# A change to a kernel

A Trainium2 kernel in Tile for eight cores. Each change is traced through the code before it is run; then its result is given, and at the end why.

## The inputs

From the reference program:

~~~python
D_MODEL = 1024
BATCH = 1
SEQ = 512
DEPTH = 1
D_MIX = D_MODEL
D_HG = D_MIX // 2
HG_HEAD_DIM = 128
HG_HEADS = D_HG // HG_HEAD_DIM
D_RG = D_MIX - D_HG
RG_BLOCKS = 8
RG_BLOCK_DIM = D_RG // RG_BLOCKS
RG_CONV_W = 4
RG_CONV_LEFT = RG_CONV_W // 2
RG_C = 8.0
D_FF = 2816
CHUNK = 64
EPS = 1e-6
N_MOD = 9
IN_COLS = 5 * D_HG + 2 * D_RG
kernel_name = "hymba_hgrn2_rglru_macaron_adaln"
~~~

The reference program's inputs, by name, type and shape, before any split over the cores:

~~~text
x: bfloat16 [1, 512, 1024]
c: bfloat16 [1, 1024]
w_ada: bfloat16 [1, 1024, 9216]
b_ada: bfloat16 [1, 9216]
ffn1_norm: bfloat16 [1, 1024]
ffn1_w1: bfloat16 [1, 1024, 2816]
ffn1_w3: bfloat16 [1, 1024, 2816]
ffn1_w2: bfloat16 [1, 2816, 1024]
mix_norm: bfloat16 [1, 1024]
w_in: bfloat16 [1, 1024, 3584]
hg_lb_fwd: bfloat16 [2, 512]
hg_lb_bwd: bfloat16 [2, 512]
hg_out_norm: bfloat16 [1, 128]
rg_conv_w: bfloat16 [1, 4, 512]
rg_conv_b: bfloat16 [1, 512]
rg_wa_fwd: bfloat16 [1, 8, 64, 64]
rg_ba_fwd: bfloat16 [1, 512]
rg_wx_fwd: bfloat16 [1, 8, 64, 64]
rg_bx_fwd: bfloat16 [1, 512]
rg_lam_fwd: bfloat16 [1, 512]
rg_wa_bwd: bfloat16 [1, 8, 64, 64]
rg_ba_bwd: bfloat16 [1, 512]
rg_wx_bwd: bfloat16 [1, 8, 64, 64]
rg_bx_bwd: bfloat16 [1, 512]
rg_lam_bwd: bfloat16 [1, 512]
w_out: bfloat16 [1, 1024, 1024]
ffn2_norm: bfloat16 [1, 1024]
ffn2_w1: bfloat16 [1, 1024, 2816]
ffn2_w3: bfloat16 [1, 1024, 2816]
ffn2_w2: bfloat16 [1, 2816, 1024]
final_norm: bfloat16 [1024]
~~~

## The kernel

This version passes the check below. Parts that the changes do not touch are left out, as marked.

~~~python
import numpy as np
import ml_dtypes
from concourse import mybir
import concourse.bass as bass
F32 = mybir.dt.float32
BF = mybir.dt.bfloat16
U8 = mybir.dt.uint8
AF = mybir.ActivationFunctionType
OP = mybir.AluOpType
ET = mybir.EngineType
G8 = [list(range(8))]
EPS = 1e-6
W8 = ("core_a", "core_b", "hbm")
NPBF = ml_dtypes.bfloat16
LV = 7
LNEXP = "natural_log_exp_and_others"
EXPTH = "exp_and_others"
SILUSET = "silu_and_others"
def input_shard_spec():
    s = {
        "x": (None, W8, None), "c": (None, W8), "w_ada": (None, W8, None),
        "ffn1_w1": (None, None, W8), "ffn1_w3": (None, None, W8), "ffn1_w2": (None, W8, None),
# ... lines 23 to 32 left out
def _tables():
    i = np.arange(128)
    u, t = i[:, None], i[None, :]
    X = u ^ t
    fl, ms = [], []
    s64, t64 = (i % 64)[:, None], np.arange(64)[None, :]
    X64 = s64 ^ t64
    for d in (0, 1):
# ... lines 41 to 56 left out
        for lv in range(LV - 1):
            m = 1 << lv
            strict = (s64 < t64) if d == 0 else (s64 > t64)
            mk.append((X64 >= m) & (X64 < 2 * m) & strict)
        mk.append(np.broadcast_to((i < 64)[:, None] if d == 0 else (i >= 64)[:, None], (128, 64)))
        ms.append(np.concatenate([c.astype(np.uint8) for c in mk], 1))
    return np.stack(fl).astype(NPBF), np.stack(ms)
def _static():
    i = np.arange(128)
    ident = (i[:, None] == i[None, :]).astype(np.float32)
    dup = ((i[:, None] % 64) == (i[None, :] % 64)).astype(np.float32)
    return np.concatenate([ident, dup, np.ones((128, 128), np.float32)], 1).astype(NPBF)
def kernel(tc, ins, outs):
    with tc.manual_schedule(engines={ET.Activation, ET.PE, ET.DVE, ET.SP, ET.Pool}):
        _body(tc, ins, outs)
def _body(tc, ins, outs):
    nc = tc.nc
    V, S, P, T, Q = nc.vector, nc.scalar, nc.gpsimd, nc.tensor, nc.sync
# ... lines 75 to 80 left out
    with (
        tc.sbuf_pool(name="sb", bufs=1) as sb,
        tc.sbuf_pool(name="wk", bufs=2) as wk,
        tc.psum_pool(name="psp", bufs=3) as psp,
        tc.psum_pool(name="pse", bufs=2) as pse,
        tc.psum_pool(name="pss", bufs=2) as pss_,
        tc.psum_pool(name="ps1", bufs=1) as ps1,
    ):
        ring = [0]
        def psum(name="p", dt=F32, shape=(128, 512), pool=None):
            if pool is None:
                pool = (psp, pse, pss_, psp, pse, pss_, psp)[ring[0] % 7]
                ring[0] += 1
            return pool.tile(list(shape), dt, name=name, tag="p")
        def warm(n, rhs, pool=None):
            d = psum("pw", pool=pool) if pool else ps1.tile([128, 512], F32, name="po")
            for _ in range(n):
                T.matmul(d[:], lhsT=rhs[:, 0:128], rhs=rhs, start=True, stop=True)
        kp = lambda ap: ap.rearrange("(k p) c -> p k c", p=128)
        rows = lambda ap: ap.rearrange("(j p) -> j p", p=128)
        zer = sb.tile([128, 512], BF, name="zer")
        st1 = sb.tile([32, 128], BF, name="st1")
        st2 = sb.tile([128, 128], BF, name="st2")
# ... lines 104 to 106 left out
        stat = sb.tile([128, 384], BF, name="stat")
        ident, dup, ones = stat[:, 0:128], stat[:, 128:256], stat[:, 256:384]
        xo = sb.tile([64, 1024], BF, name="xo")
        stc = sb.tile([1, 128], BF, name="stc")
        S.dma_start(out=stat[:], in_=stat_d[:, :])
        Q.dma_start(out=xo[:], in_=ins["x"][0])
        wadaA = sb.tile([128, 2048], BF, name="wadaA", tag="wg")
        Q.dma_start(out=wadaA[:], in_=ins["w_ada"][0, :, 0:2048])
        w1, w3, w2 = [None, None], [None, None], [None, None]
        def load_ffn(n, gate=None):
            f = "ffn%d_" % (n + 1)
            w1[n] = sb.tile([128, 8, 352], BF, name=f + "w1", tag="w1")
            w3[n] = sb.tile([128, 8, 352], BF, name=f + "w3", tag="w3")
            w2[n] = sb.tile([128, 3, 1024], BF, name=f + "w2", tag="w2")
# ... lines 121 to 123 left out
            r1, r3 = kp(ins[f + "w1"][0]), kp(ins[f + "w3"][0])
            for k in (slice(0, 1), slice(1, 3), slice(3, 4), slice(4, 8)) if n == 0 else (slice(0, 4), slice(4, 8)):
                if n == 0 and k.start == 3:
                    yield
# ... lines 128 to 137 left out
        def gate_load(eng, i, j):
            nm = "rg_%s_%s" % (("ba", "bx", "lam")[j], ("fwd", "bwd")[i])
            eng.dma_start(out=st2[37 + j:38 + j, 64 * i:64 * i + 64], in_=ins[nm][0:1, :])
        mhalf = sb.tile([128, 1], F32, name="mhalf")
        epst = sb.tile([128, 2], F32, name="epst")
        P.memset(mhalf[:], -0.5)
        P.memset(epst[:, 0:1], EPS)
        P.memset(epst[:, 1:2], 1e-18)
        P.dma_start(out=stc[:], in_=ins["c"][0:1, :])
        evA_ = sb.tile([128, 8, 16], F32, name="meA")
        xT = sb.tile([128, 8, 8, 64], BF, name="xT", tag="fe")
        with tc.collective(replica_groups=G8, shared_outs=[evA_[:], xT[:]], sems=5, stream="m") as cc:
# ... lines 150 to 156 left out
            def mods_mm(w, a, b, name, recv=True):
                n = b - a
                pm = psum("pm" + name)
                for j in range(n):
                    T.matmul(pm[:, j:j + 1], lhsT=w[:, (a + j) * 128:(a + j + 1) * 128], rhs=cs[:], start=True, stop=True)
                mine = sb.tile([128, n], F32, name="mm" + name)
                V.tensor_copy(mine[:], pm[:, 0:n])
                return mine, sb.tile([128, 8, n], F32, name="me" + name) if recv else None
            def mods_sum(m, ev, bias):
                V.tensor_reduce(m, ev[:].rearrange("p r j -> p j r"), mybir.AxisListType.X, OP.add)
                V.tensor_tensor(m, m, bias, OP.add)
            ssq = sb.tile([64, 2], F32, name="ssq")
            mse = sb.tile([64, 1], F32, name="mse")
            rst = sb.tile([64, 1], F32, name="rst")
            dg = sb.tile([64, 64], BF, name="dg")
            xnT = sb.tile([128, 8, 64], BF, name="xnT")
            S.preload_act_table_set(SILUSET)
            warm(8, zer[:])
            scr = wk.tile([64, 1024], BF, name="scr", tag="za")
# ... lines 176 to 179 left out
            V.scalar_tensor_tensor(mse[:], ssq[:, 0:1], 1024.0 * EPS, ssq[:, 1:2], OP.add, OP.add)
            P.tensor_tensor(rst[:], mse[:], mhalf[0:64, 0:1], OP.pow)
            P.dma_start(out=st2[24:32, :], in_=rows(ins["final_norm"]))
            P.dma_start(out=st2[32:33, :], in_=ins["hg_out_norm"][0:1, :])
            pst = psum("pstc", BF, (128, 1))
            T.transpose(pst[:], stc[:], ident[0:1, 0:1])
            cs = sb.tile([128, 1], BF, name="cs")
            S.activation(cs[:], pst[:], AF.Silu)
            V.tensor_scalar(dg[:], ident[0:64, 0:64], rst[:], 32.0, OP.mult, OP.mult)
            mineA, _ = mods_mm(wadaA, 0, 16, "a", False)
            px = [psum("px%d" % i, F32, (128, 256)) for i in range(2)]
            for k in range(8):
                T.matmul(px[k // 4][:, k % 4 * 64:k % 4 * 64 + 64], lhsT=xo[:, k * 128:(k + 1) * 128], rhs=dg[:], start=True, stop=True)
            p1 = psum("pst1", BF, (128, 32))
            T.transpose(p1[:], st1[:], ident[0:32, 0:32])
            v1 = sb.tile([128, 24], F32, name="v1")
            flx = xnT[:].rearrange("p d t -> p (d t)")
# ... lines 197 to 210 left out
        ga1 = sb.tile([128, 8], F32, name="ga1")
        evA = sb.tile([128, 16], F32, name="evA")
        mods_sum(evA[:], evA_, v1[:, 0:16])
        V.scalar_tensor_tensor(ga1[:], evA[:, 8:16], 1.0, v1[:, 16:24], OP.add, OP.mult)
        wa = sb.tile([128, 128], BF, name="wa")
        wx = sb.tile([128, 128], BF, name="wx")
        rxp = sb.tile([128, 516], BF, name="rxp")
        Vv = sb.tile([128, 4, 128], BF, name="Vv")
        V0 = sb.tile([128, 4, 128], BF, name="V0")
        V1 = sb.tile([128, 4, 128], BF, name="V1")
        f3 = sb.tile([128, 3, 512], BF, name="f3")
        Sin = sb.tile([128, 4, 128], BF, name="Sin")
# ... lines 223 to 228 left out
        wadaB = sb.tile([128, 3072], BF, name="wadaB", tag="wbig")
# ... lines 230 to 237 left out
        win = sb.tile([128, 8, 512], BF, name="win")
        winr = kp(ins["w_in"][0])
        Q.dma_start(out=win[:, :, 0:128], in_=winr[:, :, bass.ds(head * 128, 128)])
        tabs = sb.tile([128, ntab], BF, name="tabs")
        Q.dma_start(out=tabs[:], in_=tabs_d.rearrange("d p c -> p d c")[:, bass.ds(dr, 1), :].rearrange("p d c -> p (d c)"))
        msk = sb.tile([128, 8, 64], U8, name="msk")
# ... lines 244 to 247 left out
        wadaC = sb.tile([128, 4096], BF, name="wadaC", tag="hev2")
        def loads2(mine):
            V.tensor_copy(wadaC[0:1, 0:1], mine)
            Q.dma_start(out=wadaC[:], in_=ins["w_ada"][0, :, 5120:9216])
            Q.dma_start(out=win[:, :, 128:256], in_=winr[:, :, bass.ds(dr * 512 + head * 128 + 512, 128)])
            Q.dma_start(out=win[:, :, 384:448], in_=winr[:, :, bass.ds(pid * 64 + 3072 - dr * 512, 64)])
            Q.dma_start(out=win[:, :, 448:512], in_=winr[:, :, bass.ds(pid * 64 + 2560 + dr * 512, 64)])
        h1 = sb.tile([128, 8, 512], BF, name="h1", tag="hev")
        for k in range(8):
            xk = xT[:, k].rearrange("p r t -> p (r t)")
            if k % 3 == 1:
                S.activation(h1[:, k, :], xk, AF.Identity, scale=ga1[:, k:k + 1], bias=evA[:, k:k + 1])
            else:
                V.tensor_scalar(h1[:, k, :], xk, ga1[:, k:k + 1], evA[:, k:k + 1], OP.mult, OP.add)
        vdr = V.partition_id() % 2
        pdr = P.partition_id() % 2
        MT = [(0, 128), (128, 128), (256, 96)]
        PC = [(0, 2), (2, 4), (4, 6), (6, 7), (7, 8)]
        def ffn_up(n, rhs, ksplit, mid):
            hid = sb.tile([128, 3, 512], BF, name="hid%d" % n, tag="hid")
            acc = [(psum("pa"), psum("pb")) for _ in MT]
            def mm(mi, which, k):
                m0, mw = MT[mi]
                w = (w1, w3)[which][n]
                T.matmul(acc[mi][which][0:mw, :], lhsT=w[:, k, m0:m0 + mw], rhs=rhs(k), start=(k == 0), stop=(k == 7))
# ... lines 273 to 276 left out
            for mi, (m0, mw) in enumerate(MT):
# ... lines 278 to 281 left out
                sl = wk.tile([128, 512], BF, name="sl")
# ... lines 283 to 287 left out
        def residual(xold, sums, gate, ga, name, send, lag=2, filler=None, defer=None):
            xnew = sb.tile([128, 8, 64], F32, name="x" + name, tag="xres" + name[-1])
            xg = sb.tile([128, 8, 64], BF, name="xg" + name, tag="xg")
            sq = wk.tile([128, 8, 64], BF, name="sq")
            rr = sb.tile([128, 1, 64], BF, name="rr" + name)
            pss = ps1.tile([128, 64], F32, name="po")
            def ss(a, b):
                for d in range(a, b):
                    T.matmul(pss[:], lhsT=ones, rhs=sq[:, d, :], start=(d == 0), stop=(d == 7))
            late = []
            for a, b, pr in sums:
                if len(late) >= lag:
                    ss(*late.pop(0))
                late.append((a, b))
                if gate is None:
                    V.tensor_tensor(xnew[:, a:b, :], pr[:].rearrange("p (d t) -> p d t", t=64), xold[:, a:b, :], OP.add)
                else:
                    for d in range(a, b):
                        V.scalar_tensor_tensor(xnew[:, d, :], pr[:, (d - a) * 64:(d - a + 1) * 64], gate[:, d:d + 1],
                                               xold[:, d, :], OP.mult, OP.add)
                S.activation(sq[:, a:b], xnew[:, a:b, :], AF.Square)
                V.tensor_tensor(xg[:, a:b, :], xnew[:, a:b, :], ga[:, a:b].unsqueeze(2).broadcast_to([128, b - a, 64]), OP.mult)
                send(xg, a, b)
            def end():
# ... lines 312 to 315 left out
                ms = wk.tile([128, 64], F32, name="ms")
                S.activation(ms[:], pss[:], AF.Ln, scale=1.0 / 1024, bias=epst[:, 0:1])
                S.activation(rr[:, 0, :], ms[:], AF.Exp, scale=-0.5)
                send(rr, None, None)
                if filler:
                    sg_ = sb.tile([1, 1, 64], BF, name="sg_")
                    S.activation(sg_[:, 0, :], ms[0:1, :], AF.Exp, scale=0.5)
                    send(sg_, "rms", None)
                    filler[2]()
            if defer is not None:
                defer.append(end)
            else:
                end()
            return xnew, xg, rr
        class Gather:
            def __init__(self, name, pieces, tag):
                self.ev = sb.tile([128, 8, 8, 64], BF, name="hev" + name, tag=tag)
                self.er = sb.tile([128, 1, 8, 64], BF, name="her" + name)
                self.eg = sb.tile([1, 1, 8, 64], BF, name="heg" + name)
                self.pieces, self.incs = pieces, []
                self.outs = [self.ev[:], self.er[:], self.eg[:]]
                self.n = len(pieces) + 2
            def start(self, cc, sems):
                self.cc, self.sems = cc, sems
            def send(self, t, a, b):
                dst = self.er[:] if a is None else self.eg[:] if a == "rms" else self.ev[:, a:b]
                src = t[:] if b is None else t[:, a:b, :]
                inc = self.cc.remote_dma_broadcast_einops(dst, src, remote_sem=self.sems[len(self.incs)],
                                                          repeat="R p d t -> S p d R t")
                self.incs.append((inc, dst))
            @property
            def hv(self):
                return self.ev[:].rearrange("p d r t -> p d (r t)")
            def finish(self, part=slice(None)):
                for s_, (inc, dst) in list(zip(self.sems, self.incs))[part]:
                    self.cc.wait_inc(s_, inc, acquire=[dst])
                f = lambda ap: ap.rearrange("p d r t -> p d (r t)")
                return f(self.ev[:]), f(self.er[:])
        evC = sb.tile([128, 8, 32], F32, name="evC")
        def ffn_out(n, hid, xold, gate, ga, name, before, filler, gat):
            before()
            rcv = [sb.tile([128, 8, b - a, 64], BF, name="yrcv%d" % a, tag="yrcv%d" % a) for a, b in PC]
            snd = [sb.tile([128, b - a, 512], BF, name="ysnd%d" % a, tag="ysnd%d" % a) for a, b in PC]
            with tc.collective(replica_groups=G8, shared_outs=[r[:] for r in rcv] + gat.outs + [evC[:]], sems=len(PC) + gat.n + 1, stream="y") as cc:
                incs = []
                pys = {}
                gat.start(cc, cc.sems[len(PC):])
                def mm(dt, k):
                    if dt not in pys:
                        pys[dt] = psum("py")
                    mw = MT[k][1]
                    T.matmul(pys[dt][:], lhsT=w2[n][0:mw, k, dt * 128:(dt + 1) * 128], rhs=hid[0:mw, k, :],
                             start=(k == 0), stop=(k == 2))
# ... lines 369 to 371 left out
                for q, (a, b) in enumerate(PC):
                    for dt in range(a, b):
                        for k in range(2 if dt < 3 else 0, 3):
                            mm(dt, k)
                        py, to, sc_ = pys[dt], snd[q][:, dt - a, :], gate[:, dt:dt + 1]
                        if dt in (2, 4, 6, 7):
                            S.activation(to, py[:], AF.Copy, scale=sc_)
                        else:
                            V.tensor_scalar(to, py[:], sc_, None, OP.mult)
                    incs.append(cc.remote_dma_broadcast_einops(rcv[q][:], snd[q][:], remote_sem=cc.sems[q],
                                                               rearrange="R p d (S t) -> S p R d t"))
                    if q == 2:
                        mine, _ = mods_mm(wadaC, 0, 32, "c", False)
                        incC = cc.remote_dma_broadcast_einops(evC[:], mine[:], remote_sem=cc.sems[-1], repeat="R p f -> S p R f")
                for q in range(len(PC)):
                    cc.wait_inc(cc.sems[q], incs[q], acquire=[rcv[q][:]])
                cc.wait_inc(cc.sems[-1], incC, acquire=[evC[:]])
                def sums():
                    for q, (a, b) in enumerate(PC):
                        pr = psum("pr", F32, (128, (b - a) * 64), pool=pss_)
                        if q >= 2:
                            filler[0](q - 2)
                        for r in range(8):
                            T.matmul(pr[:], lhsT=ident, rhs=rcv[q][:, r].rearrange("p d t -> p (d t)"), start=(r == 0), stop=(r == 7))
                        yield a, b, pr
                xnew, xg, rr = residual(xold, sums(), None, ga, name, gat.send, filler=filler)
                return (xnew, xg, rr) + gat.finish(slice(1, None))
        def ffn_final(n, hv, rsb, bias, after, xold, gate, ga):
            hid = sb.tile([128, 3, 2, 256], BF, name="hid%d" % n, tag="hid")
            snd = [sb.tile([128, 8, 4, 32], BF, name="zsnd%d" % i, tag="ysnd%d" % (2 * i) if i < 3 else "zsnd3") for i in range(4)]
            rcv = [sb.tile([128, 8, 4, 32], BF, name="zrcv%d" % i, tag="yrcv%d" % (2 * i) if i < 3 else "zrcv3") for i in range(4)]
            fin = [sb.tile([128, 256], BF, name="fin%d" % s_) for s_ in range(2)]
            fe2 = sb.tile([128, 2, 8, 256], BF, name="fe2", tag="fe")
            fe = [fe2[:, s_] for s_ in range(2)]
            fr = sb.tile([128, 8, 1], F32, name="fr")
            rs = [sb.tile([128, 1], F32, name="rsf%d" % s_) for s_ in range(2)]
            xn = sb.tile([128, 4, 4, 32], F32, name="xn", tag="xn")
            xf = [sb.tile([128, 2, 32, 4], BF, name="xf%d" % s_) for s_ in range(2)]
            sq = [sb.tile([128, 2, 4, 32, 4], BF, name="sqf%d" % s_) for s_ in range(2)]
            half = lambda ap, s_: ap.rearrange("p (r s t) -> p s r t", s=2, t=32)[:, s_]
            xo_ = xold[:].rearrange("p (q c) (s t) -> p c s q t", c=2, s=2)
            gao = ga.rearrange("p (q c) -> p c q", c=2)
            acc, pys = {}, {}
            def up(s_, mi, which, ks):
                if (s_, mi, which) not in acc:
                    acc[s_, mi, which] = psum("pu", F32, (128, 256))
                m0, mw = MT[mi]
                w = (w1, w3)[which][n]
                for k in ks:
                    T.matmul(acc[s_, mi, which][0:mw, :], lhsT=w[:, k, m0:m0 + mw], rhs=half(hv[:, k, :], s_),
                             start=(k == 0), stop=(k == 7))
            def glu(s_, mi):
                mw = MT[mi][1]
                pa, pb = acc[s_, mi, 0], acc[s_, mi, 1]
                r_ = half(rsb, s_)[0:mw]
                v = lambda ap: ap.rearrange("p (r t) -> p r t", t=32)
                sl = wk.tile([128, 256], BF, name="sl")
                za = wk.tile([128, 256], F32, name="za", tag="za")
                zb = wk.tile([128, 256], BF, name="zb")
                V.tensor_tensor(v(za[0:mw]), v(pa[0:mw, :]), r_, OP.mult)
                S.activation(sl[0:mw], za[0:mw], AF.Silu, bias=bias[0:mw, mi:mi + 1])
                V.tensor_tensor(v(zb[0:mw]), v(pb[0:mw, :]), r_, OP.mult)
                V.scalar_tensor_tensor(hid[0:mw, mi, s_], zb[0:mw], bias[0:mw, 3 + mi:4 + mi], sl[0:mw], OP.add, OP.mult)
            for k in range(4):
                for mi in range(3):
                    for which in range(2):
                        up(0, mi, which, (k,))
                if k == 1:
                    after()
            for mi in range(3):
                for which in range(2):
                    up(0, mi, which, range(4, 8))
                glu(0, mi)
            for which in range(2):
                up(1, 0, which, range(8))
            glu(1, 0)
            yield
            with tc.collective(replica_groups=G8, shared_outs=[t[:] for t in rcv] + [fr[:]] + fe, sems=9, stream="y") as cc:
                incs, sems = {}, list(cc.sems)
                def bcast(key, dst, src, **kw):
                    sem = sems[len(incs)]
                    incs[key] = (sem, cc.remote_dma_broadcast_einops(dst, src, remote_sem=sem, **kw), dst)
                def arrive(*keys):
                    for key in keys:
                        sem, inc, dst = incs[key]
                        cc.wait_inc(sem, inc, acquire=[dst])
                def mm(s_, dt, k):
                    if (s_, dt) not in pys:
                        pys[s_, dt] = psum("py", F32, (128, 256))
                    mw = MT[k][1]
                    T.matmul(pys[s_, dt][:], lhsT=w2[n][0:mw, k, dt * 128:(dt + 1) * 128], rhs=hid[0:mw, k, s_],
                             start=(k == 0), stop=(k == 2))
                def down(i, pre):
                    s_, c = i // 2, i % 2
                    for q in range(4):
                        dt = q * 2 + c
                        for k in range(2 if q < pre else 0, 3):
                            mm(s_, dt, k)
                        to, pi = snd[i][:, :, q, :], pys[s_, dt][:].rearrange("p (r t) -> p r t", t=32)
                        if (q != 2 if i == 2 else q % 2):
                            S.activation(to, pi, AF.Copy, scale=gate[:, dt:dt + 1])
                        else:
                            V.tensor_scalar(to, pi, gate[:, dt:dt + 1], None, OP.mult)
                    bcast("y%d" % i, rcv[i][:], snd[i][:], rearrange="R p S q t -> S p R q t")
                def total(i):
                    s_, c = i // 2, i % 2
                    pr = psum("pr", F32, (128, 128), pool=pss_)
                    for r in range(8):
                        T.matmul(pr[:], lhsT=ident, rhs=rcv[i][:, r].rearrange("p q t -> p (q t)"), start=(r == 0), stop=(r == 7))
                    x_ = xn[:, i]
                    V.tensor_tensor(x_, pr[:].rearrange("p (q t) -> p q t", t=32), xo_[:, c, s_], OP.add)
                    V.tensor_tensor(xf[s_][:, c].rearrange("p t q -> p q t"), x_, gao[:, c].unsqueeze(2).broadcast_to([128, 4, 32]), OP.mult)
                def square(i):
                    s_, c = i // 2, i % 2
                    S.activation(sq[s_][:, c], xn[:, i].unsqueeze(3).broadcast_to([128, 4, 32, 4]), AF.Square)
                def turn(i):
                    pt = psum("pfin", BF, (128, 128), pool=psp)
                    T.transpose(pt[:], xf[i // 2][:, i % 2].rearrange("p t q -> p (t q)"), ident)
                    return pt
                def spread(i, pt):
                    s_, cs_ = i // 2, slice(i % 2 * 128, i % 2 * 128 + 128)
                    if s_ == 0:
                        S.activation(fin[s_][:, cs_], pt[:], AF.Copy, scale=rs[0][:])
                    else:
                        V.tensor_copy(fin[s_][:, cs_], pt[:])
                    bcast("f%d" % i, fe[s_][:, :, cs_], fin[s_][:, cs_], repeat="R p f -> S p R f")
                def norm(s_):
                    ps_ = psum("pq_", F32, (128, 1), pool=pse)
                    for c in range(2):
                        for q in range(4):
                            T.matmul(ps_[:], lhsT=sq[s_][:, c, q].rearrange("p t e -> p (t e)"), rhs=ones[:, 0:1],
                                     start=(c == 0 and q == 0), stop=(c == 1 and q == 3))
                    ms = wk.tile([128, 1], F32, name="ms1")
                    S.activation(ms[:], ps_[:], AF.Identity, scale=1.0 / 1024, bias=epst[:, 0:1])
                    P.tensor_tensor(rs[s_][:], ms[:], mhalf[:], OP.pow)
                ov = out[0].rearrange("(r s t) (q f) -> s (t q) r f", s=2, t=32, q=4)
                def store(s_, groups):
                    for r0, r1 in groups:
                        for r in range(r0, r1):
                            if s_ == 0:
                                pass
                            elif r % 4 != 3:
                                V.tensor_scalar(fe[s_][:, r, :], fe[s_][:, r, :], fr[:, r, :], None, OP.mult)
                            else:
                                S.activation(fe[s_][:, r, :], fe[s_][:, r, :], AF.Copy, scale=fr[:, r, :])
                        Q.dma_start(out=ov[s_][:, r0:r1, :], in_=fe[s_][:, r0:r1, :])
                down(0, 0)
                down(1, 0)
                up(1, 1, 0, range(8))
                arrive("y0", "y1")
                total(0)
                square(0)
                up(1, 1, 1, range(8))
                total(1)
                square(1)
                glu(1, 1)
                up(1, 2, 0, range(8))
                pt0, pt1 = turn(0), turn(1)
                norm(0)
                up(1, 2, 1, range(8))
                glu(1, 2)
                spread(0, pt0)
                spread(1, pt1)
                for dt in (0, 2, 4, 6):
                    mm(1, dt, 0)
                    mm(1, dt, 1)
                down(2, 4)
                down(3, 0)
                arrive("f0", "f1", "y2", "y3")
                store(0, ((0, 2), (2, 4), (4, 6), (6, 8)))
                total(2)
                square(2)
                total(3)
                square(3)
                spread(2, turn(2))
                spread(3, turn(3))
                norm(1)
                bcast("r1", fr[:], rs[1][:], repeat="R p f -> S p R f")
                arrive("f2", "f3", "r1")
                store(1, ((0, 2), (2, 8)))
        v2 = sb.tile([128, 120], F32, name="v2")
        xcur = sb.tile([128, 8, 64], F32, name="x0T", tag="xres0")
        hb = sb.tile([128, 2], F32, name="hb")
        gnh = sb.tile([128, 1], F32, name="gnh")
        lbd = sb.tile([128, 2], F32, name="lbd")
        cdiag = sb.tile([128, 4, 128], BF, name="cdiag")
        tb = lambda i, n=1: tabs[:, i * 128:(i + n) * 128]
        def mid():
            pxo = psum("pxo", BF, (128, 512))
            for k in range(8):
                T.transpose(pxo[:, k * 64:(k + 1) * 64], xo[:, k * 128:(k + 1) * 128], ident[0:64, 0:64])
            V.tensor_copy(xcur[:].rearrange("p d t -> p (d t)"), pxo[:])
            p2 = psum("pst2", BF, (128, 128))
            T.transpose(p2[:], st2[:], ident)
            V.tensor_copy(v2[:], p2[:, 0:120])
            V.tensor_scalar(hb[:], v2[:, 37:39], 0.5, None, OP.mult)
            V.tensor_scalar(gnh[:], v2[:, 32:33], 0.5, None, OP.mult)
            V.tensor_tensor(lbd[:], v2[:, 33:36:2], v2[:, 34:37:2], OP.subtract)
        mb1 = []
        def mid0():
            mine, ev = mods_mm(wadaB, 0, 24, "b")
            with tc.collective(replica_groups=G8, shared_outs=[ev[:]], sems=1, stream="mb") as cc:
                inc = cc.remote_dma_broadcast_einops(ev[:], mine[:], remote_sem=cc.sems[0], repeat="R p f -> S p R f")
                cc.wait_inc(cc.sems[0], inc, acquire=[ev[:]])
            mb1.append(ev)
            loads2(mine[0:1, 0:1])
        hid = ffn_up(0, lambda k: h1[:, k, :], 4, (mid0, mid))
        nlam = sb.tile([128, 1], F32, name="nlam")
        S.activation(nlam[:], v2[:, 39:40], AF.Softplus, scale=-1.0)
        S.preload_act_table_set(LNEXP)
        lbe_ = sb.tile([128, 2], F32, name="lbe_")
        S.activation(lbe_[:], lbd[:], AF.Exp)
        lbs = sb.tile([128, 2], F32, name="lbs")
        lb = sb.tile([128, 1], F32, name="lb")
        c2 = sb.tile([128, 2], F32, name="c2")
        nc4 = sb.tile([128, 1], F32, name="nc4")
        hsn = sb.tile([128, 2], F32, name="hsn")
        gm = sb.tile([128, 4, 8], F32, name="gm")
        rxm = sb.tile([128, 1], F32, name="rxm")
        cwm = sb.tile([128, 4], F32, name="cwm")
        evB = sb.tile([128, 56], F32, name="evB")
        def before_sums():
            mods_sum(evB[:, 0:24], mb1[0], v2[:, 64:88])
            V.tensor_scalar(gm[:, 3, :], evB[:, 0:8], 0.5, None, OP.mult)
            V.scalar_tensor_tensor(gm[:, 0, :], evB[:, 16:24], 1.0, v2[:, 8:16], OP.add, OP.mult)
            V.tensor_copy(sh23[:, 0, :], evB[:, 8:16])
        def params():
            V.tensor_scalar(lbe_[:], lbe_[:], 1.0, None, OP.add)
            V.reciprocal(lbs[:], lbe_[:])
            V.tensor_copy(lb[:], lbs[:, bass.ds(vdr, 1)])
            V.tensor_scalar(c2[:, 0:1], lb[:], -0.5, 0.5, OP.mult, OP.add)
            V.tensor_scalar(c2[:, 1:2], lb[:], -0.25, 0.25, OP.mult, OP.add)
            V.tensor_scalar(nc4[:], lb[:], 0.25, -0.25, OP.mult, OP.add)
            V.tensor_copy(rxm[:], tabs[:, 1408:1409])
            V.tensor_scalar(cwm[:], v2[:, 40:44], rxm[:], None, OP.mult)
            for j in range(4):
                V.tensor_scalar(cdiag[:, j, :], dup, cwm[:, j:j + 1], None, OP.mult)
        def params2():
            V.tensor_scalar(hsn[:, 0:1], nlam[:, 0:1], -4.0, None, OP.mult)
            V.tensor_scalar(hsn[:, 1:2], nlam[:, 0:1], 4.0, None, OP.mult)
        def params3():
            for h in (4, 2, 1):
                P.tensor_tensor(evC[:, 0:h], evC[:, 0:h], evC[:, h:2 * h], OP.add)
            P.tensor_tensor(evB[:, 24:56], evC[:, 0], v2[:, 88:120], OP.add)
            P.tensor_scalar(gm[:, 1, :], evB[:, 40:48], 1.0, None, OP.add)
            P.tensor_tensor(gm[:, 1, :], gm[:, 1, :], v2[:, 16:24], OP.mult)
            P.tensor_scalar(gm[:, 2, :], evB[:, 48:56], 0.5, None, OP.mult)
            P.tensor_copy(sh23[:, 1, :], evB[:, 32:40])
        sh23 = sb.tile([128, 2, 8], BF, name="sh23")
        brow = sb.tile([1, 128], BF, name="brow")
        fb = sb.tile([128, 3], F32, name="fb")
        pfb = [None]
        PJ = [("pf", 128), ("prg", 384), ("pq", 0)]
        def shift_mm(i):
            if pfb[0] is None:
                pfb[0] = psum("pfb", F32, (128, 3), pool=pse)
            c0 = PJ[i][1]
            for k in range(8):
                T.matmul(pfb[0][:, i:i + 1], lhsT=win[:, k, c0:c0 + 128], rhs=sh23[:, 0, k:k + 1], start=(k == 0), stop=(k == 7))
        pjs = {}
        def pj(i, k):
            nm, c0 = PJ[i]
            if i not in pjs:
                pjs[i] = psum(nm, pool=psp)
            T.matmul(pjs[i][:], lhsT=win[:, k, c0:c0 + 128], rhs=g2.hv[:, k, :], start=(k == 0), stop=(k == 7))
        def early():
            g2.finish(slice(0, 1))
            for i in range(3):
                pj(i, 0)
        def late_ops():
            V.tensor_scalar(fb[:, 0:1], pfb[0][:, 0:1], 0.5, None, OP.mult)
            V.tensor_copy(fb[:, 1:3], pfb[0][:, 1:3])
            params()
            params2()
            params3()
        g2 = Gather("2", PC, "hev")
        xcur, xg, rr, hv, er = ffn_out(0, hid, xcur, gm[:, 3, :], gm[:, 0, :], "1", before_sums, (shift_mm, early, late_ops), g2)
        RS = er[:, 0, :]
        SG = g2.eg[:].rearrange("p d r t -> p (d r t)")
        S.preload_act_table_set(EXPTH)
        ho = sb.tile([128, 8, 64], BF, name="ho")
        P.tensor_tensor(ho[:], xg[:], rr[:, 0:1, :].broadcast_to([128, 8, 64]), OP.mult)
        P.tensor_tensor(ho[:], ho[:], sh23[:, 0, :].unsqueeze(2).broadcast_to([128, 8, 64]), OP.add)
        wout = sb.tile([128, 8, 1024], BF, name="wout", tag="wbig")
        def proj(c0, name):
            pp = psum(name)
            for k in range(8):
                T.matmul(pp[:], lhsT=win[:, k, c0:c0 + 128], rhs=hv[:, k, :], start=(k == 0), stop=(k == 7))
            return pp
        flat = lambda t: t[:].rearrange("p c v -> p (c v)")
        osnd = [sb.tile([128, 512], BF, name="osnd%d" % i) for i in range(2)]
        rc = [sb.tile([128, 8, 64], BF, name="orcv%d" % i) for i in range(2)]
        g3 = Gather("3", [(0, 1), (1, 2), (2, 4), (4, 6), (6, 8)], "hev2")
        with tc.collective(replica_groups=G8, shared_outs=[r[:] for r in rc] + g3.outs, sems=2 + g3.n, stream="o") as cc:
            incs = {}
            g3.start(cc, cc.sems[2:])
            def send(i):
                incs[i] = cc.remote_dma_broadcast_einops(rc[i][:], osnd[i][:], remote_sem=cc.sems[i],
                                                         rearrange="R p (S t) -> S p R t")
            def expo(lv):
                pe = psum("pe", pool=pse)
                for c in range(4):
                    T.matmul(pe[:, c * 128:(c + 1) * 128], lhsT=lg[:, c, :], rhs=tb(lv), start=True, stop=True)
                E = sb.tile([128, 512], BF, name="E%d" % lv)
                S.activation(E[:], pe[:], AF.Exp)
                return E
            def scores(get_k, get_q, cross):
                pS = psum("pS", F32, (128, 256), pool=pss_)
                for c in range(4):
                    for h in range(2):
                        g = 1 - h if cross else h
                        ks = slice(c * 128 + h * 64, c * 128 + h * 64 + 64)
                        qs = slice(c * 128 + g * 64, c * 128 + g * 64 + 64)
                        T.matmul(pS[h * 64:(h + 1) * 64, c * 64:(c + 1) * 64], lhsT=get_k[:, ks], rhs=get_q[:, qs],
                                 start=True, stop=True)
                return pS
            mb = lambda i: msk[:, i, :].unsqueeze(1).broadcast_to([128, 4, 64])
            p3 = lambda p: p[:].rearrange("p (c t) -> p c t", t=64)
            qk = sb.tile([128, 3, 512], BF, name="qk")
            qT, kT = qk[:, 0, :], qk[:, 1, :]
            A = sb.tile([128, 2, 4, 64], BF, name="A")
            EE, MM, SS = {}, {}, {}
            def mk(lv, eng=V, dr_=None):
                m = 1 << lv
                MM[lv] = sb.tile([128, 512], BF, name="M%d" % lv)
                win2 = lambda t: t[:].rearrange("p a t -> p (a t)")[:, bass.ds((1 - (vdr if dr_ is None else dr_)) * 512, 1024)]
                for h in range(2):
                    v = lambda t: t.rearrange("p (b h i) -> p b h i", h=2, i=m)[:, :, h, :]
                    half = slice(h * 512, (h + 1) * 512)
                    e = EE[lv][:] if lv else win2(f3)[:, half]
                    eng.tensor_tensor(v(MM[lv][:]), v(e), v(win2(qk)[:, half]), OP.mult)
            def sc(lv):
                SS[lv] = scores(MM[lv], MM[lv], lv == 6)
            def put(lv):
                if lv == 6:
                    V.tensor_tensor(A[:, 1], p3(SS[lv]), mb(7), OP.mult)
                else:
                    V.copy_predicated(A[:, 0], mb(lv + 1), p3(SS[lv]))
            for k in range(1, 8):
# ... lines 711 to 716 left out
            zf = sb.tile([128, 512], F32, name="zf", tag="t1")
            V.tensor_tensor(zf[:], pf[:], RS, OP.mult)
            fth = sb.tile([128, 512], F32, name="fth", tag="t2")
            S.activation(fth[:], zf[:], AF.Tanh, scale=0.5, bias=fb[:, 0:1])
            wg = sb.tile([128, 8, 512], BF, name="wg", tag="wg")
            for w in (win[:, :, 256:384], wg, wout):
# ... lines 723 to 728 left out
            for _ in loads2_:
                pass
            S.preload_act_table_set(LNEXP)
            f1 = sb.tile([128, 512], F32, name="f1", tag="t3")
            V.tensor_scalar(f1[:], fth[:], 1.0, 1e-18, OP.add, OP.max)
            lgT = sb.tile([128, 512], BF, name="lgT")
            S.activation(lgT[:], f1[:], AF.Ln, scale=c2[:, 0:1], bias=lb[:])
            S.preload_act_table_set(EXPTH)
            P.tensor_scalar(f3[:, 0, :], f1[:], c2[:, 0:1], lb[:], OP.mult, OP.add)
            P.tensor_copy(f3[:, 2, :], f3[:, 0, :])
            zr = sb.tile([128, 512], BF, name="zr")
# ... lines 740 to 742 left out
            gx2 = sb.tile([128, 512], F32, name="gx2")
# ... lines 744 to 746 left out
            P.tensor_tensor(gx2[:], gx2[:], gx, OP.mult)
            plg = psum("plg", BF, (128, 512), pool=psp)
            for j in range(4):
                T.transpose(plg[:, j * 128:(j + 1) * 128], lgT[:, j * 128:(j + 1) * 128], ident)
            lg = sb.tile([128, 4, 128], BF, name="lg")
            V.tensor_copy(flat(lg), plg[:])
            zq = sb.tile([128, 512], BF, name="zq")
            V.tensor_tensor(zq[:], pq[:], RS, OP.mult)
            V.tensor_scalar(zq[:], zq[:], fb[:, 2:3], None, OP.add)
            V.tensor_tensor(kT, kT, RS, OP.mult)
            pc = psum("pc", pool=psp)
            for j in range(4):
                T.matmul(pc[:], lhsT=cdiag[:, j, :], rhs=rxp[:, j:j + 512], start=(j == 0), stop=(j == 3))
            xc = sb.tile([128, 512], BF, name="xc")
            S.activation(xc[0:64, :], pc[0:64, :], AF.Identity, bias=v2[0:64, 44:45])
            S.activation(xc[64:128, ::-1], pc[64:128, :], AF.Identity, bias=v2[64:128, 44:45])
            qth = sb.tile([128, 512], BF, name="qth")
            S.activation(qth[:], zq[:], AF.Tanh, scale=0.5)
            EE[6] = expo(6)
            pbv = psum("pbv", F32, (1, 128), pool=pss_)
            for k in range(8):
                T.matmul(pbv[:], lhsT=sh23[:, 0, k:k + 1], rhs=win[:, k, 256:384], start=(k == 0), stop=(k == 7))
            V.tensor_copy(brow[:], pbv[:])
            pR = psum("pR", pool=pss_)
            T.matmul(pR[:], lhsT=tb(8), rhs=flat(lg), start=True, stop=True)
            pv = ps1.tile([128, 512], F32, name="po")
            def values(c):
                for k in range(8):
                    T.matmul(pv[:, c * 128:(c + 1) * 128], lhsT=hv[:, k, c * 128:(c + 1) * 128], rhs=win[:, k, 256:384],
                             start=(k == 0), stop=False)
                T.matmul(pv[:, c * 128:(c + 1) * 128], lhsT=SG[:, c * 128:(c + 1) * 128], rhs=brow[:], start=False, stop=True)
            V.scalar_tensor_tensor(qk[:, 0, :], qth[:], 1.0, zq[:], OP.add, OP.mult)
            V.tensor_copy(qk[:, 2, :], qk[:, 0, :])
            mk(0, P, pdr)
            pr_ = psum("pr_", pool=psp)
            T.matmul(pr_[:], lhsT=wa[:], rhs=xc[:], start=True, stop=True)
            pi_ = psum("pi_", pool=psp)
            T.matmul(pi_[:], lhsT=wx[:], rhs=xc[:], start=True, stop=True)
            tr = sb.tile([128, 512], F32, name="tr", tag="t2")
            S.activation(tr[:], pr_[:], AF.Tanh, scale=0.5, bias=hb[:, 0:1])
            ti = sb.tile([128, 512], BF, name="ti")
            S.activation(ti[:], pi_[:], AF.Tanh, scale=0.5, bias=hb[:, 1:2])
            eR = sb.tile([128, 512], BF, name="eR")
            S.activation(eR[:], pR[:], AF.Exp)
            values(0)
            mk(6)
            S0 = scores(kT, qT, False)
            V.tensor_tensor(A[:, 0], p3(S0), mb(0), OP.mult)
            EE[5] = expo(5)
            pk = psum("pk", BF, (128, 512), pool=psp)
            for j in range(4):
                T.transpose(pk[:, j * 128:(j + 1) * 128], kT[:, j * 128:(j + 1) * 128], ident)
            sc(6)
            values(1)
            put(6)
            kh = sb.tile([128, 4, 128], BF, name="kh")
            V.tensor_tensor(flat(kh), eR[:], pk[:], OP.mult)
            gth = sb.tile([128, 512], F32, name="gth", tag="t1")
            S.activation(gth[:], gx2[:], AF.Tanh, scale=0.7978845608028654)
            gel = sb.tile([128, 512], BF, name="gel")
            aa = sb.tile([128, 512], F32, name="aa", tag="t3")
            S.activation(aa[:], tr[:], AF.Exp, scale=hsn[:, 0:1], bias=hsn[:, 0:1])
            a2 = sb.tile([128, 512], F32, name="a2")
            P.tensor_tensor(a2[:], aa[:], aa[:], OP.mult)
# ... lines 811 to 815 left out
            ix = sb.tile([128, 512], BF, name="ix")
# ... lines 817 to 823 left out
            EE[3] = expo(3)
            pgo = psum("pgo", F32, (128, 256), pool=psp)
            for h in range(4):
                for k in range(8):
# ... lines 828 to 830 left out
            th_ = sb.tile([128, 512], F32, name="th_")
            S.activation(th_[:], tr[:], AF.Tanh, scale=hsn[:, 1:2], bias=hsn[:, 1:2])
            gth2 = sb.tile([128, 256], F32, name="gth2")
            S.activation(gth2[:], pgo[:], AF.Tanh, scale=0.5)
            S.preload_act_table_set(LNEXP)
            pU = psum("pU", pool=psp)
            for c in range(4):
                T.matmul(pU[:, c * 128:(c + 1) * 128], lhsT=kh[:, c, :], rhs=Vv[:, c, :], start=True, stop=True)
            pU3 = pU[:].rearrange("p (c v) -> p c v", v=128)
            pD = ps1.tile([128, 4], F32, name="po")
# ... lines 841 to 843 left out
            D = sb.tile([128, 4], F32, name="D")
            S.activation(D[:], pD[:], AF.Exp)
            ppys = [pdr * (3 - 2 * i) + i for i in range(4)]
            phys = [vdr * (3 - 2 * i) + i for i in range(4)]
            Sst = sb.tile([128, 3, 128], F32, name="Sst")
# ... lines 849 to 851 left out
            EE[2] = expo(2)
            warm(3, zer[:], pse)
            S.activation(a2[:], a2[:], AF.Ln, scale=0.25, bias=epst[:, 1:2])
            sq_ = sb.tile([128, 512], BF, name="sq_")
            S.activation(sq_[:], a2[:], AF.Exp, scale=0.5)
            P.tensor_scalar(gth[:], gth[:], 1.0, None, OP.add)
            V.tensor_copy(Sst[:, 0:1, :], pU3[:, bass.ds(phys[0], 1), :])
# ... lines 859 to 866 left out
            EC = expo(7)
# ... lines 868 to 871 left out
            uu = sb.tile([128, 512], BF, name="uu")
# ... lines 873 to 878 left out
            hh = sb.tile([128, 512], BF, name="hh")
            V.tensor_tensor_scan(hh[:], aa[:], uu[:], 0.0, OP.mult, OP.add)
            ph = psum("ph", pool=psp)
            T.matmul(ph[:], lhsT=tb(9), rhs=hh[:], start=True, stop=False)
            T.matmul(ph[:], lhsT=tb(10), rhs=hh[:, ::-1], start=False, stop=True)
            Qh = sb.tile([128, 512], BF, name="Qh")
# ... lines 885 to 888 left out
            sg = sb.tile([128, 4, 64], F32, name="sg")
            V.scalar_tensor_tensor(sg[:].rearrange("p h t -> p (h t)"), gth2[:], 1.0, pgo[:], OP.add, OP.mult)
            r5 = [r[:].rearrange("p (h e) t -> p h e t", e=2) for r in rc]
            om = sb.tile([128, 2, 4, 64], BF, name="om")
            po = ps1.tile([128, 512], F32, name="po")
            for c in range(4):
                c0 = c * 128
                t0, t1 = slice(c0, c0 + 64), slice(c0 + 64, c0 + 128)
                T.matmul(po[:, c0:c0 + 128], lhsT=Sin[:, c, :], rhs=Qh[:, c0:c0 + 128], start=True, stop=False)
                T.matmul(po[:, t0], lhsT=V0[:, c, :], rhs=A[:, 0, c, :], start=False, stop=False)
                T.matmul(po[:, t0], lhsT=V1[:, c, :], rhs=A[:, 1, c, :], start=False, stop=False)
                T.matmul(po[:, t1], lhsT=V1[:, c, :], rhs=A[:, 0, c, :], start=False, stop=False)
                T.matmul(po[:, t1], lhsT=V0[:, c, :], rhs=A[:, 1, c, :], start=False, stop=True)
            S.copy(osnd[0][:], po[:])
            send(0)
            pb3 = psum("pb3", F32, (128, 6), pool=psp)
            def shift3(w):
                for mi, (m0, mw) in enumerate(MT):
                    for k in range(8):
                        T.matmul(pb3[0:mw, w * 3 + mi:w * 3 + mi + 1], lhsT=(w1, w3)[w][1][:, k, m0:m0 + mw], rhs=sh23[:, 1, k:k + 1],
                                 start=(k == 0), stop=(k == 7))
            shift3(0)
            shift3(1)
            b3 = sb.tile([128, 6], F32, name="b3")
# ... lines 913 to 921 left out
            so = sb.tile([128, 4, 64], BF, name="so")
# ... lines 923 to 927 left out
            def wo(dt, half):
                for k in range(half * 4, half * 4 + 4):
                    r_ = og[:, k, :] if k < 4 else om[:, 1, k - 4, :]
                    T.matmul(pyo[dt // 2][:, dt % 2 * 64:dt % 2 * 64 + 64], lhsT=wout[:, k, dt * 128:(dt + 1) * 128], rhs=r_,
                             start=False, stop=(dt % 2 == 1 and half == 0 and k == 3))
            for dt in range(5):
                wo(dt, 1)
            pso = psum("pso", F32, (128, 256), pool=psp)
            T.matmul(pso[:], lhsT=ones, rhs=so[:].rearrange("p h t -> p (h t)"), start=True, stop=True)
            for dt in range(5, 8):
                wo(dt, 1)
            mo = sb.tile([128, 256], F32, name="mo")
            S.activation(mo[:], pso[:], AF.Ln, scale=1.0 / 128, bias=epst[:, 0:1])
            ro = sb.tile([128, 256], F32, name="ro")
            S.activation(ro[:], mo[:], AF.Exp, scale=-0.5)
            og = sb.tile([128, 4, 64], BF, name="og")
            V.tensor_tensor(og[:], sg[:], ro[:].rearrange("p (h t) -> p h t", t=64), OP.mult)
            warm(3, zer[:], psp)
            after = []
            def mix_sums():
                for q in range(4):
                    wo(2 * q, 0)
                    wo(2 * q + 1, 0)
                    if q == 0:
                        yield 0, 1, pyo[0][:, 0:64]
                        yield 1, 2, pyo[0][:, 64:128]
                    else:
                        yield 2 * q, 2 * q + 2, pyo[q]
            xcur, _, _ = residual(xcur, mix_sums(), evB[:, 24:32], gm[:, 1, :], "2", g3.send, lag=6, defer=after)
            warm(3, zer[:], psp)
            hv3, _ = g3.finish(slice(0, 5))
            def rest():
                after[0]()
                S.preload_act_table_set(SILUSET)
                g3.finish(slice(5, 6))
            last = ffn_final(1, hv3, g3.er[:, 0].rearrange("p r t -> p (r t)"), b3, rest, xcur, gm[:, 2, :], v2[:, 24:32])
# ... lines 964 to 967 left out
~~~

## The check

Each version is built for the chip and then run in the instruction-level simulator with its race detector on. The run must end, and the outputs must be finite and agree with the reference within bounds. A version can fail by a data race, a semaphore race, a deadlock, NaN or inf, wrong values, a read of memory that it has not written, or a refusal by the build. The simulator fills memory that was never written with NaN and refuses most reads of bytes that still belong to an earlier tile. Tile gives a tile its slot at its first write; tiles of one tag take their slots in the order in which the code first writes them, while other ready work may be reordered; a deadlock over slots is found when the kernel is built.

## Change 1, to the kernel above

~~~diff
--- before.py
+++ after.py
@@ -475,35 +475,51 @@
                     bcast("y%d" % i, rcv[i][:], snd[i][:], rearrange="R p S q t -> S p R q t")
                 def total(i):
                     s_, c = i // 2, i % 2
-                    pr = psum("pr", F32, (128, 128), pool=pss_)
-                    for r in range(8):
-                        T.matmul(pr[:], lhsT=ident, rhs=rcv[i][:, r].rearrange("p q t -> p (q t)"), start=(r == 0), stop=(r == 7))
+                    if s_ == 0:
+                        rv = rcv[i][:].rearrange("p r q t -> p r (q t)")
+                        a4 = sb.tile([128, 4, 128], F32, name="a4_%d" % i, tag="t%d" % (i + 1))
+                        P.tensor_tensor(a4[:], rv[:, 0:4], rv[:, 4:8], OP.add)
+                        P.tensor_tensor(a4[:, 0:2], a4[:, 0:2], a4[:, 2:4], OP.add)
+                        P.tensor_tensor(a4[:, 0], a4[:, 0], a4[:, 1], OP.add)
+                        pr = a4[:, 0]
+                    else:
+                        pr = psum("pr", F32, (128, 128), pool=pss_)
+                        for r in range(8):
+                            T.matmul(pr[:], lhsT=ident, rhs=rcv[i][:, r].rearrange("p q t -> p (q t)"), start=(r == 0), stop=(r == 7))
+                        pr = pr[:]
                     x_ = xn[:, i]
-                    V.tensor_tensor(x_, pr[:].rearrange("p (q t) -> p q t", t=32), xo_[:, c, s_], OP.add)
+                    V.tensor_tensor(x_, pr.rearrange("p (q t) -> p q t", t=32), xo_[:, c, s_], OP.add)
                     V.tensor_tensor(xf[s_][:, c].rearrange("p t q -> p q t"), x_, gao[:, c].unsqueeze(2).broadcast_to([128, 4, 32]), OP.mult)
                 def square(i):
                     s_, c = i // 2, i % 2
                     S.activation(sq[s_][:, c], xn[:, i].unsqueeze(3).broadcast_to([128, 4, 32, 4]), AF.Square)
+                ptf = [None]
                 def turn(i):
-                    pt = psum("pfin", BF, (128, 128), pool=psp)
-                    T.transpose(pt[:], xf[i // 2][:, i % 2].rearrange("p t q -> p (t q)"), ident)
+                    if i != 1:
+                        ptf[0] = psum("pfin", BF, (128, 2, 128), pool=psp)
+                    pt = ptf[0][:, i % 2 if i < 2 else 0]
+                    T.transpose(pt, xf[i // 2][:, i % 2].rearrange("p t q -> p (t q)"), ident)
                     return pt
                 def spread(i, pt):
                     s_, cs_ = i // 2, slice(i % 2 * 128, i % 2 * 128 + 128)
                     if s_ == 0:
-                        S.activation(fin[s_][:, cs_], pt[:], AF.Copy, scale=rs[0][:])
+                        S.activation(fin[s_][:, cs_], pt, AF.Copy, scale=rs[0][:])
                     else:
-                        V.tensor_copy(fin[s_][:, cs_], pt[:])
+                        V.tensor_copy(fin[s_][:, cs_], pt)
                     bcast("f%d" % i, fe[s_][:, :, cs_], fin[s_][:, cs_], repeat="R p f -> S p R f")
                 def norm(s_):
-                    ps_ = psum("pq_", F32, (128, 1), pool=pse)
+                    ps_ = ps1.tile([128, 1], F32, name="po")
                     for c in range(2):
                         for q in range(4):
                             T.matmul(ps_[:], lhsT=sq[s_][:, c, q].rearrange("p t e -> p (t e)"), rhs=ones[:, 0:1],
                                      start=(c == 0 and q == 0), stop=(c == 1 and q == 3))
                     ms = wk.tile([128, 1], F32, name="ms1")
-                    S.activation(ms[:], ps_[:], AF.Identity, scale=1.0 / 1024, bias=epst[:, 0:1])
-                    P.tensor_tensor(rs[s_][:], ms[:], mhalf[:], OP.pow)
+                    if s_ == 0:
+                        S.activation(ms[:], ps_[:], AF.Identity, scale=1.0 / 1024, bias=epst[:, 0:1])
+                        P.tensor_tensor(rs[s_][:], ms[:], mhalf[:], OP.pow)
+                    else:
+                        S.activation(ms[:], ps_[:], AF.Ln, scale=1.0 / 1024, bias=epst[:, 0:1])
+                        S.activation(rs[s_][:], ms[:], AF.Exp, scale=-0.5)
                 ov = out[0].rearrange("(r s t) (q f) -> s (t q) r f", s=2, t=32, q=4)
                 def store(s_, groups):
                     for r0, r1 in groups:
@@ -519,31 +535,32 @@
                 down(1, 0)
                 up(1, 1, 0, range(8))
                 arrive("y0", "y1")
+                up(1, 1, 1, range(8))
+                glu(1, 1)
                 total(0)
                 square(0)
-                up(1, 1, 1, range(8))
+                up(1, 2, 0, range(8))
+                up(1, 2, 1, range(8))
+                glu(1, 2)
                 total(1)
                 square(1)
-                glu(1, 1)
-                up(1, 2, 0, range(8))
-                pt0, pt1 = turn(0), turn(1)
-                norm(0)
-                up(1, 2, 1, range(8))
-                glu(1, 2)
-                spread(0, pt0)
-                spread(1, pt1)
                 for dt in (0, 2, 4, 6):
                     mm(1, dt, 0)
                     mm(1, dt, 1)
+                pt0, pt1 = turn(0), turn(1)
+                norm(0)
                 down(2, 4)
+                spread(0, pt0)
+                spread(1, pt1)
                 down(3, 0)
+                S.preload_act_table_set(LNEXP)
                 arrive("f0", "f1", "y2", "y3")
                 store(0, ((0, 2), (2, 4), (4, 6), (6, 8)))
                 total(2)
                 square(2)
+                spread(2, turn(2))
                 total(3)
                 square(3)
-                spread(2, turn(2))
                 spread(3, turn(3))
                 norm(1)
                 bcast("r1", fr[:], rs[1][:], repeat="R p f -> S p R f")
~~~

### Trace

1. The hunks, in diff order.
 - `total`: for `s_ == 0` the eight identity matmuls into a `pss_` bank become three `P.tensor_tensor` adds into `a4_0` / `a4_1` (F32, [128,4,128], tags "t1" / "t2"). For `s_ == 1` the matmuls stay, and `pr` becomes an AP.
 - `turn`: turns 0 and 1 share one `psp` tile `pfin`, BF (128,2,128). Turns 2 and 3 get a new tile each, half 0.
 - `spread`: `pt[:]` becomes `pt`.
 - `norm`: its tile moves from `pse` to `ps1` "po". `norm(1)` computes by Ln and Exp on ScalarE in place of the `pow`.
 - Main sequence: `up`/`glu` of half 1 go around `total(0)`, and `total(1)` goes after `glu(1, 2)`. The turns and `norm(0)` follow the four `mm` pairs, the spreads follow `down(2, 4)`, LNEXP is preloaded after `down(3, 0)`, and `spread(2, turn(2))` precedes `total(3)`.

2. Shapes of the new adds. `rcv[i]` is [128,8,4,32] BF, so `rv` is [128,8,128] with (q t) contiguous. Add 1: `rv[:, 0:4]` + `rv[:, 4:8]` into [128,4,128]. Add 2: `a4[:, 0:2]` += `a4[:, 2:4]`. Add 3: `a4[:, 0]` += `a4[:, 1]`. With inputs r0..r7, slot 0 holds r0+r4, then r0+r4+r2+r6, then all eight. Each rank is counted once, in F32. All operands are SBUF, so the Trainium skill's rule that GpSimd cannot touch PSUM (PSUM page) is not met. In-place output equals the first input element for element.

3. Does the second add read stale bytes of the first? The GPSIMD page warns that consecutive Pool instructions are no barrier between the Q7 cores where one reads partitions that another core wrote. Here every add stays on its own partitions, and Tile tracks the RAW on `a4` besides. VectorE's read of `a4[:, 0]` is a tracked dependency on the third add. Closed.

4. Does `rcv` land before Pool reads it? `arrive("y0", "y1")` runs `cc.wait_inc(sem, inc, acquire=[dst])` on `rcv[0]` and `rcv[1]` and precedes `total(0)` and `total(1)`. The acquire names the buffer, so a Pool reader depends on it as PE did. The printed `params3` reads `evC` on Pool after the same kind of acquire.

5. Tags "t1" and "t2". Printed earlier holders are `zf`, `gth` (t1) and `fth`, `tr` (t2), each [128,512] F32 = 2048 bytes. `a4` is 4·128·4 = 2048 bytes, so nothing grows. The printed readers (`th_` for `tr`, the `gth` uses) lie before `ffn_final` in the code and depend on nothing in it. `a4_0` and `a4_1` use different tags, so neither waits on the other. No printed t1 or t2 tile comes after them.

6. The shared `pfin`. `turn(0)`: `i != 1`, allocate, `pt` = half 0. `turn(1)`: no allocation, half 1 at byte 256. `turn(2)`, `turn(3)`: allocate, half 0. Does the second transpose spoil the first? The PSUM page states that a 2-byte transpose writes pairs as aligned words and overwrites without accumulating. A unit-step run of 128 from byte 256 is aligned, and clearing bits leaves data alone. PE writes both halves before either `spread` reads; were ScalarE's read of half 0 to meet PE's write of half 1, Tile serializes a same-bank pair within a tile. Closed.

7. `ps1` with one buffer. The previous "po" tile is `pss` of `residual` "2". Its printed reader is the Ln in `end`, run through `rest` at `k == 1` of the first `up` loop, long before `norm(0)`. `norm(0)`'s tile is freed by the Identity activation to `ms`; `norm(1)` comes later. No printed `warm` takes `ps1` in between. Some lines of `end` are left out; nothing is rested on them.

8. Slots and engine order, half 1. Ring order is psp, pse, pss, psp, pse, pss, psp, and the start is unknown. PE order: up(1,1) two banks, up(1,2) two banks, four `py` with k=0,1, then `pfin`, `norm(0)`, then k=2. Can the four open `py` starve `pfin`? Any four neighbours in the cycle of seven hold at most two psp, two pse, two pss (6,0,1,2 gives two psp; 3,4,5,6 gives two). That leaves psp a third slot, whose earlier holder is a bank drained before, by `glu` or `down`. `glu(1, 1)` and `glu(1, 2)` need only earlier matmuls. So no bank waits on a later PE instruction. `down(3, 0)` opens four more `py` while `pfin` may be live: again at most two psp plus it, and the spreads precede `down(3, 0)`'s drains on ScalarE.

9. Cross-engine cycle? `turn(1)` and `norm(0)` now stand before `down(2)`'s k=2 matmuls. They need `xf` from VectorE's `total(1)`, `sq` from `square(1)`, Pool's adds and y0, y1 arrivals. y0 and y1 leave in `down(0, 0)` and `down(1, 0)` on every core, before all of this. VectorE order is glu(1,1), total(0), glu(1,2), total(1), then drains; none looks forward. Pool order is the adds, then the `pow` fed by `norm(0)`. `spread(0)` needs that `pow`, issued before it. No cycle.

10. Semaphores. `sem = sems[len(incs)]` now hands out y0, y1, y2, f0, f1, y3, f2, f3, r1: nine keys, `sems=9`, one each, the same on each core. `arrive` looks up by key. Both y2 and f0 are broadcast before `arrive("f0", "f1", "y2", "y3")`.

11. Activation tables. After LNEXP is preloaded, ScalarE runs Square, Ln, Exp and Copy. The last Silu is in `glu(1, 2)`, earlier in ScalarE's order. The ScalarE page puts exp and ln in one set and cheap functions in every set; `residual` already runs Square beside Ln and Exp. exp(−0.5·ln(ps/1024 + EPS)) is the same power −1/2 as before, and `rs[1]` is written before `bcast("r1", ...)`.

12. `spread(2, turn(2))` before `total(3)`: `turn(2)` needs `xf[1][:, 0]` only, which `total(2)` wrote. `pr` of `total(2)` and `total(3)` uses the two `pss_` slots, read by VectorE at once. The two SBUF inputs of VectorE's add in `total(0)` both start at partition 0. `fin[1]` is copied unscaled, and `store(1)` scales by `fr`, as its unchanged lines do.

13. Weighing: no fault was followed to a failure. The riskiest new access is Pool's read of `rcv[0]`, which the acquire in `arrive("y0", "y1")` closes; the next is the shared `pfin` bank, closed by both transposes preceding both spreads and by the slot count. The forecast is that the version passes.

Verdict before the run: it passes the check (chance of passing: 90 in 100).

### Result

The version passed the check.

## Why change 1 passed

A near version deadlocked:

~~~text
concourse.bass_interp.DeadlockException: Deadlock detected!
Tile pfin_1582 (needed by I-1583, InstMatmult from kernel.py::498) is waiting for a slot of tag 'p' of pool 'psp' (bufs=3); all of that tag's slots are held by pfin_1580, py_1571, py_1574.
If the tiles on a line above must be live at the same time, raise bufs= for their tag or give some of them another tag.
Core 0, ins I-1585, InstMatmult from kernel.py::511 deadlocked waiting for instruction I-1583, InstMatmult from kernel.py::498 to start in instruction I-1585
Core 0, ins I-1586, InstMatmult from kernel.py::511 deadlocked waiting for instruction I-1585, InstMatmult from kernel.py::511 to start in instruction I-1586
[cut]
~~~

From that version to this one:

~~~diff
--- before.py
+++ after.py
@@ -494,17 +494,20 @@
                     s_, c = i // 2, i % 2
                     S.activation(sq[s_][:, c], xn[:, i].unsqueeze(3).broadcast_to([128, 4, 32, 4]), AF.Square)
+                ptf = [None]
                 def turn(i):
-                    pt = psum("pfin", BF, (128, 128), pool=psp)
-                    T.transpose(pt[:], xf[i // 2][:, i % 2].rearrange("p t q -> p (t q)"), ident)
+                    if i != 1:
+                        ptf[0] = psum("pfin", BF, (128, 2, 128), pool=psp)
+                    pt = ptf[0][:, i % 2 if i < 2 else 0]
+                    T.transpose(pt, xf[i // 2][:, i % 2].rearrange("p t q -> p (t q)"), ident)
                     return pt
                 def spread(i, pt):
                     s_, cs_ = i // 2, slice(i % 2 * 128, i % 2 * 128 + 128)
                     if s_ == 0:
-                        S.activation(fin[s_][:, cs_], pt[:], AF.Copy, scale=rs[0][:])
+                        S.activation(fin[s_][:, cs_], pt, AF.Copy, scale=rs[0][:])
                     else:
-                        V.tensor_copy(fin[s_][:, cs_], pt[:])
+                        V.tensor_copy(fin[s_][:, cs_], pt)
                     bcast("f%d" % i, fe[s_][:, :, cs_], fin[s_][:, cs_], repeat="R p f -> S p R f")
                 def norm(s_):
-                    ps_ = psum("pq_", F32, (128, 1), pool=pse)
+                    ps_ = ps1.tile([128, 1], F32, name="po")
                     for c in range(2):
                         for q in range(4):
~~~

The tightest place is the `psp` pool, three slots of tag "p". When the turns run, four `py` tiles opened by `mm(1, dt, 0)` and `mm(1, dt, 1)` are still live, since their k=2 matmuls come only in `down(2, 4)`, after the turns on PE. Any four neighbours in the cycle `(psp, pse, pss_, psp, pse, pss_, psp)` put at most two tiles in `psp`, so one slot is left for the transposes.

The line that keeps to one slot is `if i != 1:` before `ptf[0] = psum("pfin", BF, (128, 2, 128), pool=psp)`: turns 0 and 1 share one tile, half each.

The near version allocated a `pfin` per turn. Its message shows the result: `pfin_1582` waits while `pfin_1580`, `py_1571` and `py_1574` hold all three slots. `pfin_1580` is freed only by `spread`, which needs `rs[0]` from `norm(0)`, whose matmuls (I-1585 and I-1586, from line 511, the `T.matmul` of `norm`) stand behind the blocked transpose I-1583. The `py` tiles need PE matmuls later still.

The rule, from the message: a tile waits until a slot of its tag is free. `norm` on `ps1`, the other difference, keeps its tile out of `pse`, which the open `py` tiles may fill; the message names no wait there.

On a chip. No chip run of this version is shown, and a pass in the simulator leaves that open.

The trace in hindsight. The forecast was right. Step 8 decided it: two `py` in `psp` plus one shared `pfin` fill three slots, and the near version's message names exactly two `py` beside a `pfin`.

Step 10 is true: `down(2, 4)` precedes both spreads and `down(3, 0)` follows them, which gives y2, f0, f1, y3 as it lists, nine keys for nine semaphores.

Step 4 holds because `wait_inc` makes later accesses of the acquired buffer wait, and Pool's adds are such accesses. Steps 5 and 7 stop at left-out lines; the result settles the doubt that a hidden t1, t2 or "po" holder blocks.

To carry over. When transposes move to a point where accumulators opened on the same rotating PSUM pools still await later matmuls, count the slots those hold in the transposes' pool, and check that whatever frees each transpose tile is not queued behind the next one.
